# A change to a kernel

A Trainium2 kernel in Tile. Each change is traced through the code before it is run; then its result is given, and at the end why.

## The inputs

From the reference program:

~~~python
D_MODEL = 2048
BATCH = 1
SEQ = 256
DEPTH = 1
S5_WIDTH = D_MODEL // 2
S5_GROUP = 16
S5_GROUPS = S5_WIDTH // S5_GROUP
S5_STATE = 64
S5_DT_MIN = 0.001
S5_DT_MAX = 0.1
DN_HEADS = 8
DN_DK = 128
DN_DV = 128
DN_QK_WIDTH = DN_HEADS * DN_DK
DN_V_WIDTH = DN_HEADS * DN_DV
DN_CONV = 4
DN_CHUNK = 64
DN_DT_MIN = 0.001
DN_DT_MAX = 0.1
FFN_DIM = 5632
FFN_CONV = 3
NORM_EPS = 1e-6
OFF_U = S5_WIDTH
OFF_QKV = OFF_U + 2 * DN_QK_WIDTH + DN_V_WIDTH
OFF_Z = OFF_QKV + DN_V_WIDTH
OFF_BETA = OFF_Z + DN_HEADS
OFF_ALPHA = OFF_BETA + DN_HEADS
OFF_GS = OFF_ALPHA + D_MODEL
N_IN = OFF_GS + D_MODEL
SPLITS = [OFF_U, OFF_QKV, OFF_Z, OFF_BETA, OFF_ALPHA, OFF_GS]
kernel_name = "hybrid_s5_gdn_convffn"
~~~

The reference program's inputs, by name, type and shape:

~~~text
x: float32 [1, 256, 2048]
mix_norm_w: float32 [1, 2048]
w_in: float32 [1, 2048, 9232]
s5_log_dt: float32 [1, 64]
s5_a_re: float32 [1, 64, 64]
s5_a_im: float32 [1, 64, 64]
s5_b_re: float32 [1, 64, 64, 16]
s5_b_im: float32 [1, 64, 64, 16]
s5_c_re: float32 [1, 64, 16, 64]
s5_c_im: float32 [1, 64, 16, 64]
s5_d: float32 [1, 1024]
s5_glu_w: float32 [1, 1024, 4096]
dn_conv_w: float32 [1, 4, 3072]
dn_a_log: float32 [1, 8]
dn_dt_bias: float32 [1, 8]
dn_norm_w: float32 [1, 128]
dn_proj_w: float32 [1, 1024, 2048]
w_out: float32 [1, 2048, 2048]
ffn_norm_w: float32 [1, 2048]
ffn_up: float32 [1, 2048, 11264]
ffn_conv_w: float32 [1, 3, 11264]
ffn_down: float32 [1, 5632, 2048]
final_norm_w: float32 [2048]
~~~

## The kernel

This version passes the check below. Parts that the changes do not touch are left out, as marked.

~~~python
import math
from contextlib import ExitStack
import numpy as np
import concourse.bass as bass
import concourse.tile as tile
from concourse import mybir
from concourse._compat import with_exitstack
F32 = mybir.dt.float32
F32R = mybir.dt.float32r
AF = mybir.ActivationFunctionType
ALU = mybir.AluOpType
AX = mybir.AxisListType
PSUM = bass.MemoryType.PSUM
T = 256
D = 2048
KD = D // 128
S5W = 1024
NCT = S5W // 128
NQ = 32
M2 = T // 2
H = 8
DK = 128
FF = 5632
NFF = FF // 128
EPS = 1e-6
MAGIC = 1.5 * 2.0 ** 23
TWO_PI = 2.0 * math.pi
# ... lines 28 to 30 left out
PI_IN = 3.1415925
TURN = 6.2831850
RATES = (1.5, 0.7, 1.0, 3.0)
EVAC = 2500
WARM = 8
NORM = (2.3, 2.0)
STEPS = (2, 4, 5, 3)
_C = {}
def _consts():
    cols = []
    off = 0
    def add(name, a):
        nonlocal off
        _C[name] = (off, off + a.shape[1])
        off += a.shape[1]
        cols.append(a.astype(np.float32))
    p = np.arange(128)
    r = p % 64
    par = p // 64
    c = np.arange(64)
    same = par[:, None] == par[None, :]
    add("ident", np.eye(128))
    add("e4", (p % 32 == 0)[:, None])
    add("sel", (p[:, None] % 16 == np.arange(16)[None, :]) & (p[:, None] < 32))
    first = off
    add("pw", np.stack([np.full(128, 0.5)] * 4 + [np.full(128, -0.5)] * 4, 1))
    add("i2", (r[:, None] == c[None, :]))
    add("neg", np.where(c[None, :] >= r[:, None], 0.0, -1e30))
    add("m1", ((r[:, None] % 2 == 0) & (c[None, :] == r[:, None] + 1)))
# ... lines 60 to 67 left out
    add("same", same)
    return first, second, np.ascontiguousarray(np.concatenate(cols, 1))
NCONST_A, NCONST_B, _CONST = _consts()
_W = (128, 9, 264, 96)
COLS = [(sum(_W[:i]), sum(_W[:i + 1])) for i in range(4)]
NCOL_A, NCOL_B, NCOL = (COLS[i][1] for i in (1, 2, 3))
def f32(ap):
    return ap.bitcast(F32)
@with_exitstack
def hybrid_trunk(ctx: ExitStack, tc: tile.TileContext, x, x_t, cols, s5_bc, w_in, s5_glu_w, dn_a_log, dn_dt_bias,
                 dn_proj_w, w_out, ffn_up, ffn_down, final_norm_w, consts, out):
    nc = tc.nc
    V, A, G, PE, SP = nc.vector, nc.scalar, nc.gpsimd, nc.tensor, nc.sync
    x, out = x[0], out[0]
    w_in, glu_w, dn_proj_w, w_out = w_in[0], s5_glu_w[0], dn_proj_w[0], w_out[0]
    ffn_up, ffn_down = ffn_up[0], ffn_down[0]
    base = ctx.enter_context(tc.tile_pool(name="base", bufs=1))
    wp = ctx.enter_context(tc.tile_pool(name="wp", bufs=2))
    ev = ctx.enter_context(tc.tile_pool(name="ev", bufs=2))
    pmm = ctx.enter_context(tc.tile_pool(name="pmm", bufs=4, space=PSUM))
    paux = ctx.enter_context(tc.tile_pool(name="paux", bufs=4, space=PSUM))
    def place(pool, n):
        G.memset(pool.tile([128, n], F32, name="place")[:, :1], 0.0)
    def aux():
        return paux.tile([128, 512], F32, tag="aux", name="aux")
    recent = {}
    extra = []
    turn = [0]
    ahead = []
    def load(w, kc, kk, c0, ncol):
        wr = wp.tile([128, kk, ncol], F32, tag="wr", name="wr", bufs=3)
        with tc.high_priority(offset=3000):
            SP.dma_start(wr, w[kc * 128:(kc + kk) * 128, c0:c0 + ncol].rearrange("(k p) c -> p k c", p=128))
        return wr
    def load_split(w, kc, kk, c0, ncol):
        wr = ahead.pop(0) if ahead else load(w, kc, kk, c0, ncol)
        parts = []
        hk = kk // 2
        for i in range(2):
            turn[0] += 1
            pool = extra[0] if extra and turn[0] % 6 >= 4 else wp
            nb = 2 if pool is not wp else 4
            wh = pool.tile([128, hk, ncol], F32R, tag="wh", name="wh", bufs=nb)
            wl = pool.tile([128, hk, ncol], F32R, tag="wl", name="wl", bufs=nb)
            with tc.high_priority(offset=2000):
                A.copy(wh, wr[:, i * hk:(i + 1) * hk])
                recent["split"] = V.tensor_tensor(wl, wr[:, i * hk:(i + 1) * hk], f32(wh), op=ALU.subtract)
            parts.append((wh, wl))
        return [(h[:, k], l[:, k]) for h, l in parts for k in range(hk)]
    def bank():
        return pmm.tile([128, 512], F32, tag="mm", name="mm")
    def stream(w, kt, c0, ncol, acts, on_tile, first_ct=None, halves=True, bank=bank):
        nt = ncol // 128
        ct0 = c0 // 128 if first_ct is None else first_ct
        kk = min(kt, 1024 // ncol)
        ps = [bank() for _ in range(nt)]
        for kc in range(0, kt, kk):
            for k, (wh, wl) in enumerate(load_split(w, kc, kk, c0, ncol)):
                kg = kc + k
                first, last = kg == 0, kg == kt - 1
                for j in range(nt):
                    cs = slice(j * 128, (j + 1) * 128)
                    if halves:
                        PE.matmul(ps[j], wh[:, cs], acts[:, kg, :], start=first, stop=False)
                    else:
                        PE.matmul(ps[j][:, :T], wh[:, cs], acts[:, kg, :T], start=first, stop=False)
                        PE.matmul(ps[j][:, :T], wh[:, cs], acts[:, kg, T:], start=False, stop=False)
                    recent["mm"] = PE.matmul(ps[j][:, :T], wl[:, cs], acts[:, kg, :T], start=False, stop=last)
            yield
        for j in range(nt):
            on_tile(ct0 + j, ps[j])
    def stream_tok(w, kt, c0, acts, on_block, col0=None, tail=0):
        ps = [bank() for _ in range(2)]
        def mms(kc, wt, h, out=None, cols=slice(0, 512), first=False):
            out = ps[h] if out is None else out
            for k, (wh, wl) in enumerate(wt):
                kg = kc + k
                hi = acts[:, kg, 128 * h:128 * (h + 1)]
                lo = acts[:, kg, T + 128 * h:T + 128 * (h + 1)]
                PE.matmul(out, hi, wh[:, cols], start=(kg == 0 or (first and k == 0)), stop=False)
                PE.matmul(out, hi, wl[:, cols], start=False, stop=False)
                PE.matmul(out, lo, wh[:, cols], start=False, stop=(kg == kt - 1))
        c = c0 if col0 is None else col0
        late = []
        for kc in range(0, kt, 2):
# ... lines 153 to 162 left out
        if not tail:
            on_block(c, 1, ps[1])
            return
        rest = bank()[:, :256]
        for kc, wt in late[-2:]:
            mms(kc, wt, 1, ps[1][:, :256], slice(0, 256))
        for kc, wt in late[-2:]:
            mms(kc, wt, 1, rest, slice(256, 512), kc == late[-2][0])
        on_block(c, 1, ps[1][:, :256])
        on_block(c + 256, 1, ps[1][:, 256:], rest)
    def evac(ps, dst):
        tmp = ev.tile([128, T], F32, tag="evt", name="evt")
        A.copy(tmp, ps[:, T:])
        V.tensor_tensor(dst, ps[:, :T], tmp, op=ALU.add)
    def split(src, hi, lo):
        A.copy(hi, src)
        V.tensor_tensor(lo, src, f32(hi), op=ALU.subtract)
    def chain(*gens):
        for g in gens:
            yield from g
    def blocks(w, kt, c0, c1, acts, on_tile, first_ct=None, halves=True):
        for c in range(c0, c1, 256):
            yield from stream(w, kt, c, 256, acts, on_tile,
                              None if first_ct is None else first_ct + (c - c0) // 128, halves)
    def blocks_tok(w, kt, c0, c1, acts, on_block):
        for c in range(c0, c1, 512):
            yield from stream_tok(w, kt, c, acts, on_block, c - c0)
    later = []
    def defer(steps, f):
        later.append([steps, f])
    def drive(main, aux_gen=None, rate=1.0):
        acc = 0.0
        for _ in main:
            due = [e for e in later if e[0] <= 1]
            later[:] = [[n - 1, f] for n, f in later if n > 1]
            for _, f in due:
                f()
            if aux_gen is not None:
                acc += rate
                while acc >= 1.0:
                    acc -= 1.0
                    next(aux_gen, None)
    def drain(gen):
        for _ in gen:
            pass
    pcol = base.tile([128, NCOL_A], F32, name="pcol")
    cmix, cd = (pcol[:, a:b] for a, b in COLS[:2])
    cst = base.tile([128, NCONST_A], F32, name="cst")
    half_pi = base.tile([128, 1], F32, name="half_pi")
    mh = base.tile([128, 2], F32, name="mh")
    rs = base.tile([128, 2], F32, name="rs")
    rb = base.tile([128, T], F32, name="rb")
    hbuf = base.tile([128, KD, 2 * T], F32R, tag="h", name="h1")
    p1stack = ExitStack()
    p1 = p1stack.enter_context(tc.tile_pool(name="p1", bufs=1))
    xt = p1.tile([128, KD, T], F32, tag="g16a", name="xt")
    xv = x_t.rearrange("(k p) t -> p k t", p=128)
    def C(name):
        a, b = _C[name]
        return cst[:, a:b]
    ident = C("ident")
    V.memset(half_pi, math.pi / 2)
    V.memset(mh, -0.5)
    p2stack = ExitStack()
    p2 = p2stack.enter_context(tc.tile_pool(name="p2", bufs=1))
    kq = p2.tile([128, 2, 4, 4, 2, 64], F32, name="kq")
    vv = p2.tile([128, 4, 4, 2, 64], F32, name="vv")
    zt = p2.tile([128, 4, 4, 2, 64], F32, name="zt")
    ustack = ExitStack()
    u = ustack.enter_context(tc.tile_pool(name="up", bufs=1)).tile([128, NCT, 2, M2], F32, name="u")
    s5stack = ExitStack()
    s5 = s5stack.enter_context(tc.tile_pool(name="s5", bufs=1))
    prm = s5.tile([128, NCOL - NCOL_B], F32, name="prm")
    lr, li, ldt = prm[:, :32], prm[:, 32:64], prm[:, 64:96]
    with tc.high_priority(offset=10000):
        last = None
        def then(dst, src):
            nonlocal last
            if last is None:
                last = SP.dma_start(dst, src)
            else:
                with tc.issue_after(last.ins):
                    last = SP.dma_start(dst, src)
        def then_w(k, n=2):
            nonlocal last
            if n == 2:
                ahead.append(wp.tile([128, 2, 512], F32, tag="wr", name="wr", bufs=3))
            then(ahead[-1][:, k % 2:k % 2 + n], w_in[k * 128:(k + n) * 128, :512].rearrange("(k p) c -> p k c", p=128))
        ahead.append(wp.tile([128, 2, 512], F32, tag="wr", name="wr", bufs=3))
        then_w(0, 1)
        then(xt[:, 0:2], xv[:, 0:2])
        then(pcol, cols[:, :NCOL_A])
        then_w(1, 1)
        then(prm, cols[:, NCOL_B:])
        then(xt[:, 2:4], xv[:, 2:4])
        then_w(2)
# ... lines 259 to 263 left out
        then_w(8)
        then(cst, consts[:, :NCONST_A])
        then(xt[:, 12:16], xv[:, 12:16])
    scr0 = s5.tile([128, 4096], F32, tag="scr", name="scr0")
    pos = [0]
    def sl(n, *dims):
        a = scr0[:, pos[0]:pos[0] + n]
        pos[0] += n
        return a
    eb, dt, lrdt, mag, th = (sl(32) for _ in range(5))
    ones = zt.rearrange("p n h g s -> p (n h g s)")[:, :128]
    dg0 = zt.rearrange("p n h g s -> p (n h g s)")[:, 128:384]
# ... lines 276 to 279 left out
    G.tensor_tensor(dt, eb, ldt, op=ALU.pow)
    def split_x(k):
        w = cmix[:, 96 + k:97 + k]
        A.activation(hbuf[:, k, :T], xt[:, k], AF.Copy, scale=w)
        V.scalar_tensor_tensor(hbuf[:, k, T:], xt[:, k], w, f32(hbuf[:, k, :T]), op0=ALU.mult, op1=ALU.subtract)
    def warm_up():
        ps = aux()
        for _ in range(WARM):
            PE.matmul(ps[:, :128], ones, ones, start=True, stop=True)
    warm_up()
    def norm_x():
        ps = aux()
        for k in range(KD):
            split_x(k)
            if k % 2:
                A.activation(sqx[:, T * (k - 1):T * (k + 1)], xt[:, k - 1:k + 1].rearrange("p k t -> p (k t)"), AF.Square)
            if k == KD - 1:
                with tc.issue_after(recent["mm"].ins):
                    for i in range(KD):
                        r = slice(32 * (i % 4), 32 * (i % 4) + 32)
                        PE.matmul(ps[r, :T], ones[:, :32], sqx[:, T * i:T * (i + 1)], start=(i < 4), stop=(i >= KD - 4),
                                  skip_group_check=True, tile_position=(0, 32 * (i % 4)))
            if k == 5:
                V.tensor_tensor(lrdt, lr, dt, op=ALU.mult)
# ... lines 304 to 308 left out
        for _ in range(2):
            yield
        ps = aux()
        for h in range(2):
            PE.matmul(ps[:, h:h + 1], tot[:, 128 * h:128 * (h + 1)], C("e4"), start=True, stop=True)
        with tc.high_priority(offset=1000):
            V.tensor_scalar(rs, ps[:, :2], 1.0 / D, EPS, op0=ALU.mult, op1=ALU.add)
            recent["rs"] = G.tensor_tensor(rs, rs, mh, op=ALU.pow)
        for _ in range(3):
            yield
        with tc.high_priority(offset=1000):
            for h in range(2):
                A.activation(dg0[:, 128 * h:128 * (h + 1)], ident, AF.Copy, scale=rs[:, h:h + 1])
        ps = aux()
        PE.matmul(ps[:, :T], ones, dg0, start=True, stop=True)
        recent["rb"] = A.copy(rb, ps[:, :T])
        while not waiting:
            yield
        for ct, ps in waiting:
            on_u(ct, ps)
        yield
    bx = s5.tile([128, NCT, 2, 2, 128], F32, name="bx")
    ct_ = s5.tile([128, 4, NCT, 128], F32, name="ct")
    ht = s5.tile([128, NCT, 128], F32, name="ht")
    lo_t = s5.tile([128, NQ, 16], F32, name="lo_t")
    hi_t = s5.tile([128, NQ, 8], F32, name="hi_t")
    col = s5.tile([128, 5, NQ], F32, name="col")
    us = s5.tile([128, NCT, 2, M2], F32, name="us")
    def s5_prep():
        bn = s5.tile([128, 2, NQ, 16], F32, tag="X", name="bn")
        SP.dma_start(bn.rearrange("p i q h -> p i (q h)"), s5_bc[:, :2])
        n0, hl, ll = sl(32), sl(32), sl(32)
        V.tensor_scalar(n0, th, 1.0 / TWO_PI, MAGIC, op0=ALU.mult, op1=ALU.add)
        V.tensor_scalar(n0, n0, MAGIC, None, op0=ALU.subtract)
        V.scalar_tensor_tensor(hl, n0, -C1, th, op0=ALU.mult, op1=ALU.add)
        V.scalar_tensor_tensor(hl, n0, -C2, hl, op0=ALU.mult, op1=ALU.add)
        V.tensor_scalar(ll, n0, -C3, None, op0=ALU.mult)
        yield
        hk, nk, lk, ang = (sl(256).rearrange("p (j q) -> p j q", j=8) for _ in range(4))
        for j in range(8):
            V.tensor_scalar(hk[:, j], hl, float(2 ** j), None, op0=ALU.mult)
            V.tensor_scalar(lk[:, j], ll, float(2 ** j), None, op0=ALU.mult)
        yield
        V.tensor_scalar(nk, hk, 1.0 / TWO_PI, MAGIC, op0=ALU.mult, op1=ALU.add)
        V.tensor_scalar(nk, nk, MAGIC, None, op0=ALU.subtract)
        V.scalar_tensor_tensor(hk, nk, -C1, hk, op0=ALU.mult, op1=ALU.add)
        V.scalar_tensor_tensor(hk, nk, -C2, hk, op0=ALU.mult, op1=ALU.add)
        yield
        V.scalar_tensor_tensor(lk, nk, -C3, lk, op0=ALU.mult, op1=ALU.add)
        V.tensor_tensor(ang, hk, lk, op=ALU.add)
        V.tensor_scalar(ang, ang, PI_IN, -PI_IN, op0=ALU.min, op1=ALU.max)
        yield
        ab, sn, cs, sh = (sl(32) for _ in range(4))
        V.scalar_tensor_tensor(ab, ang[:, 0], -1.0, ang[:, 0], op0=ALU.mult, op1=ALU.max)
        with tc.issue_after(recent["rb"].ins):
            A.activation(sn, ang[:, 0], AF.Sin)
        A.activation(cs, ab, AF.Sin, bias=half_pi, scale=-1.0)
        A.activation(sh, ang[:, 0], AF.Sin, scale=0.5)
        tn = nk
        V.tensor_scalar(tn, ang, 1.0 / TWO_PI, None, op0=ALU.mult)
        for tab, j0, nb in ((lo_t, 1, 4), (hi_t, 5, 3)):
            V.memset(tab[:, :, 0:1], 0.0)
            for k in range(nb):
                n = 2 ** k
                V.tensor_tensor(tab[:, :, n:2 * n], tab[:, :, :n], tn[:, j0 + k, :, None].to_broadcast([128, NQ, n]), op=ALU.add)
            wrap = sl(NQ * 2 ** nb).rearrange("p (q n) -> p q n", q=NQ)
            V.tensor_scalar(wrap, tab, MAGIC, None, op0=ALU.add)
            V.tensor_scalar(wrap, wrap, MAGIC, None, op0=ALU.subtract)
            V.tensor_tensor(tab, tab, wrap, op=ALU.subtract)
            yield
        ar, ai, m2, cr, ci = (col[:, i, :] for i in range(5))
        yield
        with tc.issue_after(recent["split"].ins):
            V.tensor_tensor(ar, mag, cs, op=ALU.mult)
            V.tensor_tensor(ai, mag, sn, op=ALU.mult)
            V.tensor_tensor(m2, mag, mag, op=ALU.mult)
            nr, t0, den = sl(32), sl(32), sl(32)
            V.tensor_tensor(t0, sh, sh, op=ALU.mult)
            V.scalar_tensor_tensor(t0, t0, 2.0, mag, op0=ALU.mult, op1=ALU.mult)
            V.scalar_tensor_tensor(nr, mag, -1.0, t0, op0=ALU.add, op1=ALU.subtract)
        V.tensor_tensor(den, lr, lr, op=ALU.mult)
        V.tensor_tensor(t0, li, li, op=ALU.mult)
        V.tensor_tensor(den, den, t0, op=ALU.add)
        V.reciprocal(den, den)
        yield
        V.tensor_tensor(cr, nr, lr, op=ALU.mult)
        V.tensor_tensor(t0, ai, li, op=ALU.mult)
        V.tensor_tensor(cr, cr, t0, op=ALU.add)
        V.tensor_tensor(cr, cr, den, op=ALU.mult)
        V.tensor_tensor(ci, ai, lr, op=ALU.mult)
        V.tensor_tensor(t0, nr, li, op=ALU.mult)
        V.tensor_tensor(ci, ci, t0, op=ALU.subtract)
        V.tensor_tensor(ci, ci, den, op=ALU.mult)
        yield
        t1 = s5.tile([128, NQ, 16], F32, tag="tmp", name="t1", bufs=2)
        t2 = s5.tile([128, NQ, 16], F32, tag="tmp", name="t2", bufs=2)
        def cmul(o, i, f_re, f_im):
            fr = f_re[:, :, None].to_broadcast([128, NQ, 16])
            fi = f_im[:, :, None].to_broadcast([128, NQ, 16])
            V.tensor_tensor(t1, i[0], fr, op=ALU.mult)
            V.tensor_tensor(t2, i[1], fi, op=ALU.mult)
            V.tensor_tensor(o[0], t1, t2, op=ALU.subtract)
            yield
            V.tensor_tensor(t1, i[0], fi, op=ALU.mult)
            V.tensor_tensor(t2, i[1], fr, op=ALU.mult)
            V.tensor_tensor(o[1], t1, t2, op=ALU.add)
            yield
        bni = [bn[:, i] for i in range(2)]
        bbi = [sl(512).rearrange("p (q h) -> p q h", q=NQ) for _ in range(2)]
        yield from cmul(bbi, bni, cr, ci)
        yield from cmul(bni, bbi, ar, ai)
        bm = p1.tile([128, 2, NQ, 2, 2, 16], F32, tag="g16a", name="bm")
        with tc.issue_after(recent["rs"].ins):
            G.memset(bm, 0.0)
        for i in range(2):
            for e, src in enumerate((bni[i], bbi[i])):
                for r in range(2):
                    A.copy(bm[64 * r:64 * r + 64, i, :, e, r, :], src[64 * r:64 * r + 64])
        for _ in range(STEPS[0]):
            yield
        for c in range(NCT):
            ps = aux()
            for s in range(2):
                for i in range(2):
                    o = 256 * s + 128 * i
                    PE.transpose(ps[:, o:o + 128], bm[:, i, 4 * c + 2 * s:4 * c + 2 * s + 2].rearrange("p q e r h -> p (q e r h)"), ident)
            A.copy(bx[:, c].rearrange("p s i n -> p (s i n)"), ps)
            if c % 2:
                yield
        cn = s5.tile([128, 2, NQ, 16], F32, tag="tab", name="cn")
        SP.dma_start(cn.rearrange("p i q h -> p i (q h)"), s5_bc[:, 2:])
        G.memset(ct_[:, :2], 0.0)
        for i in range(2):
            for r in range(2):
                A.activation(ct_[64 * r:64 * r + 64, i].rearrange("p c (q r h) -> p (c q) r h", q=4, r=2)[:, :, r], cn[64 * r:64 * r + 64, i],
                             AF.Copy, scale=1.0 - 2.0 * i)
        yield
        cv = [ct_[:, i].rearrange("p c (q s) -> p (c q) s", q=4) for i in range(4)]
        for q0 in range(0, NQ, 16):
            q = slice(q0, q0 + 16)
            t1 = s5.tile([128, 16, 32], F32, tag="tmp", name="t1", bufs=2)
            t2 = s5.tile([128, 16, 32], F32, tag="tmp", name="t2", bufs=2)
            fr = ar[:, q, None].to_broadcast([128, 16, 32])
            fi = ai[:, q, None].to_broadcast([128, 16, 32])
            V.tensor_tensor(t1, cv[0][:, q], fr, op=ALU.mult)
            V.tensor_tensor(t2, cv[1][:, q], fi, op=ALU.mult)
            V.tensor_tensor(cv[2][:, q], t1, t2, op=ALU.add)
            yield
            V.tensor_tensor(t1, cv[1][:, q], fr, op=ALU.mult)
            V.tensor_tensor(t2, cv[0][:, q], fi, op=ALU.mult)
            V.tensor_tensor(cv[3][:, q], t1, t2, op=ALU.subtract)
            yield
        G.memset(ht, 0.0)
        ps = aux()
        for c in range(NCT):
            for pr in range(4):
                q = 4 * c + pr
                for i in range(2):
                    PE.matmul(ps[32 * pr:32 * pr + 32, 32 * c:32 * c + 32],
                              bm[:, i, q, 1].rearrange("p r h -> p (r h)"), cv[i][:, q],
                              start=(i == 0), stop=(i == 1), tile_position=(0, 32 * pr))
        for pr in range(4):
            A.copy(ht[32 * pr:32 * pr + 32, :, 32 * pr:32 * pr + 32],
                   ps[32 * pr:32 * pr + 32, :256].rearrange("p (c s) -> p c s", c=NCT))
        yield
    def s5_tile(c):
        scr = s5.tile([128, 4, 1024], F32, tag="scr", name="scr")
        av, bv, zv, wv = (scr[:, i, :].rearrange("p (q i m) -> p q i m", q=4, i=2) for i in range(4))
        tab = s5.tile([128, 2, 4, M2], F32, tag="tab", name="tab")
        tn = s5.tile([128, 4, 8, 16], F32, tag="tmp", name="tn", bufs=2)
        rn = s5.tile([128, 4, 8, 16], F32, tag="tmp", name="rn", bufs=2)
        q4 = slice(4 * c, 4 * c + 4)
        V.tensor_tensor(tn, hi_t[:, q4, :, None].to_broadcast([128, 4, 8, 16]),
                        lo_t[:, q4, None, :].to_broadcast([128, 4, 8, 16]), op=ALU.add)
        V.tensor_scalar(rn, tn, MAGIC, None, op0=ALU.add)
        V.scalar_tensor_tensor(tn, rn, MAGIC, tn, op0=ALU.subtract, op1=ALU.subtract)
        A.activation(rn, tn, AF.Abs)
        A.activation(tab[:, 0].rearrange("p q m -> p (q m)"), rn.rearrange("p q a b -> p (q a b)"), AF.Sin,
                     bias=half_pi, scale=-TURN)
        A.activation(tab[:, 1].rearrange("p q m -> p (q m)"), tn.rearrange("p q a b -> p (q a b)"), AF.Sin, scale=-TURN)
        yield
        pss = [aux() for _ in range(2)]
        for s in range(2):
            for i in range(2):
                for b in range(2):
                    rows = slice(64 * b, 64 * b + 64)
                    PE.matmul(pss[b][:, 256 * s + 128 * i:256 * s + 128 * i + 128], bx[rows, c, s, i, :], us[rows, c, s, :],
                              start=True, stop=True)
        for b in range(2):
            pv = pss[b].rearrange("p (s i m) -> p s i m", s=2, i=2)
            V.tensor_tensor(av[:, b::2], pv, tab[:, 0, b::2, None, :].to_broadcast([128, 2, 2, M2]), op=ALU.mult)
            V.tensor_tensor(bv[:, b::2], pv, tab[:, 1, b::2, None, :].to_broadcast([128, 2, 2, M2]), op=ALU.mult)
            yield
        V.tensor_tensor(zv[:, :, 0], av[:, :, 0], bv[:, :, 1], op=ALU.add)
        V.tensor_tensor(zv[:, :, 1], av[:, :, 1], bv[:, :, 0], op=ALU.subtract)
        yield
        for pr in range(4):
            m2 = col[:, 2, 4 * c + pr:4 * c + pr + 1].to_broadcast([128, M2])
            for i in range(2):
                V.tensor_tensor_scan(wv[:, pr, i], m2, zv[:, pr, i], 0.0, ALU.mult, ALU.add)
            if pr % 2:
                yield
        X = s5.tile([128, 2, 4, M2 + 1], F32, tag="X", name="X")
        G.memset(X[:, :, :, 0:1], 0.0)
        V.tensor_tensor(av, wv, tab[:, 0, :, None, :].to_broadcast([128, 4, 2, M2]), op=ALU.mult)
        yield
        V.tensor_tensor(bv, wv, tab[:, 1, :, None, :].to_broadcast([128, 4, 2, M2]), op=ALU.mult)
        yield
        V.tensor_tensor(X[:, 0, :, 1:], av[:, :, 0], bv[:, :, 1], op=ALU.subtract)
        V.tensor_tensor(X[:, 1, :, 1:], bv[:, :, 0], av[:, :, 1], op=ALU.add)
        yield
        ps = aux()
        for e in range(2):
            for i in range(3 - e):
                for pr in range(4):
                    r = slice(32 * pr, 32 * pr + 32)
                    if i < 2:
                        lhs, rhs = ct_[:, (2 if e == 0 else 0) + i, c, r], X[:, i, pr, e:e + M2]
                    else:
                        lhs, rhs = ht[:, c, r], u[:, c, 0, :]
                    PE.matmul(ps[r, M2 * e:M2 * (e + 1)], lhs, rhs, start=(i == 0), stop=(i == 2 - e),
                              skip_group_check=True, tile_position=(0, 32 * pr))
        uc = u[:, c].rearrange("p e m -> p (e m)")
        V.scalar_tensor_tensor(uc, uc, cd[:, c:c + 1], ps[:, :T], op0=ALU.mult, op1=ALU.add)
        yield
    def s5_all():
        yield from s5_prep()
        for c in range(NCT):
            yield from s5_tile(c)
    def on_u(ct, ps):
        with tc.high_priority(offset=EVAC):
            V.tensor_tensor(u[:, ct].rearrange("p e m -> p m e"), ps[:, :T].rearrange("p (m e) -> p m e", e=2),
                            rb.rearrange("p (m e) -> p m e", e=2), op=ALU.mult)
        if ct % 4 == 3:
            cs = slice(ct - 3, ct + 1)
            for s in range(2):
                for b in range(2):
                    for e in range(2):
                        pr = 2 * s + b
                        G.dma_start(us[64 * b + 32 * e:64 * b + 32 * e + 32, cs, s, :], u[32 * pr:32 * pr + 32, cs, e, :])
    waiting = []
    def on_u_late(ct, ps):
        waiting.append((ct, ps))
    def chunked(t, hd):
        return t[:, :, hd % 4, hd // 4, :]
    def by_chunk(ap):
        return ap.rearrange("p (n s) -> p n s", n=4)
    def on_qkv(ct, ps):
        c = ct - 8
        pad = ev.tile([128, 3 + T], F32, tag="pad", name="pad")
        G.memset(pad[:, :3], 0.0)
        with tc.high_priority(offset=EVAC):
            V.tensor_tensor(pad[:, 3:], ps[:, :T], rb, op=ALU.mult)
        acc = ev.tile([128, T], F32, tag="cacc", name="cacc")
        A.activation(acc, pad[:, 3:], AF.Copy, scale=cmix[:, 72 + c:73 + c])
        for k in (2, 1, 0):
            V.scalar_tensor_tensor(acc, pad[:, k:k + T], cmix[:, 24 * k + c:24 * k + c + 1], acc, op0=ALU.mult, op1=ALU.add)
        A.activation(chunked(kq[:, 1 - c // 8] if c < 16 else vv, c % 8), by_chunk(acc), AF.Silu)
    def on_z(ct, ps):
        tmp = ev.tile([128, T], F32, tag="evt", name="evt")
        with tc.high_priority(offset=EVAC):
            V.tensor_tensor(tmp, ps[:, :T], rb, op=ALU.mult)
        A.activation(chunked(zt, ct - 32), by_chunk(tmp), AF.Silu)
    nx = norm_x()
    for _ in range(4):
        next(nx)
    s5g = chain(nx, s5_all())
    drive(stream(w_in, KD, 0, 512, hbuf, on_u_late, halves=False), nx, NORM[0])
    drive(stream(w_in, KD, 512, 256, hbuf, on_u, halves=False, bank=aux), s5g, NORM[1])
    drive(stream(w_in, KD, 768, 256, hbuf, on_u, halves=False), s5g, RATES[0])
    drive(blocks(w_in, KD, 1024, 4096, hbuf, on_qkv, halves=False), s5g, RATES[1])
    drive(blocks(w_in, KD, 4096, 5120, hbuf, on_z, halves=False), s5g, RATES[2])
    g1 = p1.tile([128, 2, D], F32, tag="g16a", name="g1")
    def gate(dst):
        def f(c0, h, ps):
            recent["sig"] = A.activation(dst[:, h, c0:c0 + 512], ps, AF.Sigmoid, scale=rs[:, h:h + 1])
        return f
    drive(blocks_tok(w_in, KD, 5136, 7184, hbuf, gate(g1)), s5g, RATES[2])
    drain(s5g)
    s5stack.close()
    rstack = ExitStack()
    rp_ = rstack.enter_context(tc.tile_pool(name="rp", bufs=1, side="right"))
    ys5 = rp_.tile([128, NCT, 2 * T], F32R, name="ys5")
    ydn = rp_.tile([128, H, 2 * T], F32R, name="ydn")
    g2 = rp_.tile([128, 2, D], F32, name="g2")
    place(rp_, 24)
    with tc.issue_after(recent["sig"].ins):
        for c in range(NCT):
            y = ev.tile([128, T], F32, tag="cacc", name="yg")
# ... lines 598 to 600 left out
    dn = p2stack.enter_context(tc.tile_pool(name="dn", bufs=1))
    gt = dn.tile([128, 16], F32, name="gt")
    bt = dn.tile([128, 16], F32, name="bt")
    eg = dn.tile([128, 4, 16], F32, name="eg")
    neg_eg = dn.tile([128, 16], F32, name="neg_eg")
    dtab = dn.tile([128, 16, 64], F32, name="dtab")
    st = dn.tile([128, 2, 4, 128], F32, name="st")
    cst2 = dn.tile([128, NCONST_B - NCONST_A], F32, name="cst2")
    sums = dn.tile([128, 4, 128], F32, tag="vn", name="sums")
    same = ev.tile([128, 128], F32, tag="pad", name="same")
    vec = dn.tile([128, 2, H], F32, name="vec")
    SP.dma_start(cst2, consts[:, NCONST_A:NCONST_B])
    SP.dma_start(sums.rearrange("p i n -> p (i n)"), consts[:, NCONST_B:NCONST_B + 512])
    SP.dma_start(same, consts[:, NCONST_B + 512:])
    SP.dma_start(vec[:, 0], dn_a_log[0:1].to_broadcast([128, H]))
    SP.dma_start(vec[:, 1], dn_dt_bias[0:1].to_broadcast([128, H]))
    def K(name):
        a, b = _C[name]
        return cst2[:, a - NCONST_A:b - NCONST_A]
    def stream_ba():
        ps = bank()
        wr = wp.tile([128, KD, 16], F32, tag="wr", name="wr", bufs=3)
        SP.dma_start(wr, w_in[:, 5120:5136].rearrange("(k p) c -> p k c", p=128))
        for kc in range(0, KD, 4):
            wb = wp.tile([128, 4, 128], F32R, tag="wh", name="wb", bufs=4)
            G.memset(f32(wb[:, :, 32:]), 0.0)
            split(wr[:, kc:kc + 4], wb[:, :, :16], wb[:, :, 16:32])
            for k in range(4):
                PE.matmul(ps, wb[:, k, :], hbuf[:, kc + k, :], start=(kc + k == 0), stop=(kc + k == KD - 1))
            yield
        recent["ba"] = ps
    def decays(ps):
        bap = ev.tile([128, T], F32, tag="cacc", name="bap")
        A.copy(bap[:32], ps[:32, T:])
        V.tensor_tensor(bap[:32], ps[:32, :T], bap[:32], op=ALU.add)
        V.tensor_tensor(bap[:32], bap[:32], rb[:32], op=ALU.mult)
        for _ in range(STEPS[1]):
            yield
        na = dn.tile([128, 1, H], F32, name="na")
        A.activation(na[:, 0], vec[:, 0], AF.Exp)
        pt = aux()
        for n in range(4):
            for g in range(2):
                PE.matmul(pt[64 * g:64 * g + 64, 16 * n:16 * (n + 1)], bap[:32, 64 * n:64 * n + 64], C("sel")[:32], start=True, stop=True)
        pv = pt[:, :64].rearrange("p (n s e) -> p n s e", n=4, s=2)
        w = dn.tile([128, 16, 4, H], F32, tag="o", name="w")
        xa, m, ab, e, s, s2, p, t, b = (w[:, i] for i in range(9))
        A.activation(b, pv[:, :, 0, :], AF.Exp, scale=-1.0)
        V.tensor_scalar(b, b, 1.0, None, op0=ALU.add)
        V.tensor_tensor(xa, pv[:, :, 1, :], vec[:, 1:2].to_broadcast([128, 4, H]), op=ALU.add)
        V.tensor_scalar(m, xa, 0.0, None, op0=ALU.max)
        V.scalar_tensor_tensor(ab, xa, -1.0, xa, op0=ALU.mult, op1=ALU.max)
        A.activation(e, ab, AF.Exp, scale=-1.0)
        V.tensor_scalar(t, e, 2.0, None, op0=ALU.add)
        V.reciprocal(t, t)
        V.tensor_tensor(s, e, t, op=ALU.mult)
        V.tensor_tensor(s2, s, s, op=ALU.mult)
# ... lines 658 to 660 left out
        V.scalar_tensor_tensor(p, p, 1.0, s, op0=ALU.add, op1=ALU.mult)
        V.scalar_tensor_tensor(m, p, 2.0, m, op0=ALU.mult, op1=ALU.add)
        g4, b4 = (a.rearrange("p (n h) -> p n h", n=4) for a in (gt, bt))
        for g in range(2):
            r, hs = slice(64 * g, 64 * g + 64), slice(4 * g, 4 * g + 4)
            V.reciprocal(b4[r], b[r, :, hs])
            V.scalar_tensor_tensor(g4[r], m[r, :, hs], -1.0, na[r, :, hs].to_broadcast([64, 4, 4]), op0=ALU.mult, op1=ALU.mult)
        for _ in range(STEPS[2]):
            yield
        pc = aux()
        for i in range(4):
            PE.matmul(pc[:, 16 * i:16 * (i + 1)], sums[:, i, :], gt, start=True, stop=True)
        gc = dn.tile([128, 16], F32, name="gc")
        A.activation(eg.rearrange("p i n -> p (i n)"), pc[:, :64], AF.Exp)
        V.tensor_copy(gc, pc[:, :16])
        V.tensor_scalar(neg_eg, eg[:, 0], -1.0, None, op0=ALU.mult)
        for q in range(2):
            gb = gc[:, 8 * q:8 * q + 8, None].to_broadcast([128, 8, 64])
            dg = dn.tile([128, 8, 64], F32, tag="vs", name="dg", bufs=2)
            V.tensor_tensor(dg, K("i2")[:, None, :].to_broadcast([128, 8, 64]), gb, op=ALU.mult)
            yield
            pd = aux()
            PE.matmul(pd, same, dg.rearrange("p h c -> p (h c)"), start=True, stop=True)
            t = dn.tile([128, 8, 64], F32, tag="o", name="t")
            V.tensor_tensor(t, pd.rearrange("p (h c) -> p h c", h=8), gb, op=ALU.subtract)
            V.tensor_tensor(t, t, K("neg")[:, None, :].to_broadcast([128, 8, 64]), op=ALU.add)
            A.activation(dtab[:, 8 * q:8 * q + 8], t, AF.Exp)
    def h4(ap):
        return ap.rearrange("p (h c) -> p h c", h=4)
    def bc4(ap, n):
        return ap[:, :, None].to_broadcast([ap.shape[0], 4, n])
    def cat(ap):
        return ap.rearrange("p h c -> p (h c)")
    held = {}
    rows = [slice(64 * g, 64 * g + 64) for g in range(2)]
    tbs = [dn.tile([128, 4, 128], F32, name=f"tb{i}") for i in range(2)]
    xbs = [dn.tile([128, 4, 128], F32, name=f"xb{i}") for i in range(3)]
    for t in tbs + xbs:
        G.memset(t, 0.0)
    def dn_pre(n):
        i4 = slice(4 * n, 4 * n + 4)
        sm = dn.tile([128, 6, 8], F32, tag="sm", name="sm", bufs=4)
        ssq, rp, brk, f_ = (sm[:, i] for i in range(4))
        ke = dn.tile([128, 4, 128], F32, tag="ke", name="ke", bufs=3)
        for i in range(2):
            ps = aux()
            for h in range(4):
                PE.transpose(ps[:, 128 * h:128 * (h + 1)], kq[:, i, n, h].rearrange("p g s -> p (g s)"), ident)
            sq = ev.tile([128, 128], F32, tag="pad", name="sq")
            for h in range(4):
# ... lines 711 to 714 left out
        V.tensor_scalar(ssq, ssq, EPS, None, op0=ALU.add)
# ... lines 716 to 718 left out
        yield
        ps = aux()
        for h in range(4):
            for g in range(2):
                PE.matmul(ps[64 * g:64 * g + 64, 128 * h:128 * (h + 1)], kq[:, 0, n, h, g], kq[:, :, n, h, g],
                          start=True, stop=True)
        par = n % 2
        tb, xb = tbs[par], xbs[n % 3]
        at = dn.tile([128, 4, 64], F32, tag="at", name="at", bufs=3)
        tm = dn.tile([128, 4, 64], F32, tag=f"nm{par}", name="tm")
# ... lines 729 to 735 left out
        def cb(name):
            return K(name)[:, None, :].to_broadcast([128, 4, 64])
        def transpose_nm():
            xm = ev.tile([128, 4, 64], F32, tag="cacc", name="xm")
            V.transpose(cat(xm), cat(nm))
            for g in range(2):
                A.copy(xb[rows[g], :, 64 * g:64 * g + 64], xm[rows[g]])
        def even(t, b):
            return t.rearrange("p h (j t b) -> p h j t b", t=2, b=b)[:, :, :, 0]
        def mm(lhs, rhs):
            ps = aux()
            for h in range(4):
                PE.matmul(ps[32 * h:32 * h + 32, :128], lhs[:, h], rhs[:, h], start=True, stop=True, tile_position=(0, 32 * h))
            return ps[:, :128]
        def turned(t):
            ps = aux()
            PE.transpose(ps[:, :128], t, ident)
            return ps[:, :128]
        def evens(b):
            ne = dn.tile([128, 4, 32], F32, tag=f"pm{par}", name="ne")
            A.copy(ne.rearrange("p h (j b) -> p h j b", b=b), even(nm, b))
            return ne
        xm = ev.tile([128, 4, 64], F32, tag="cacc", name="xm")
        V.tensor_tensor(xm, tm, cb("m1"), op=ALU.mult)
        V.tensor_tensor(xm, cb("i2"), xm, op=ALU.subtract)
        nm = dn.tile([128, 4, 64], F32, tag=f"nm{par}", name="nm")
# ... lines 762 to 765 left out
        for b in (2, 4, 8, 16, 32):
# ... lines 767 to 770 left out
            pt = ev.tile([128, 128], F32, tag="evt", name="pt")
# ... lines 772 to 774 left out
            pm = dn.tile([128, 4, 32], F32, tag=f"pm{par}", name="pm")
            A.copy(cat(pm), turned(pt))
            yield
            if b < 32:
                qt = ev.tile([128, 128], F32, tag="evt", name="qt")
# ... lines 780 to 795 left out
        vs = dn.tile([128, 4, 128], F32, tag="vs", name="vs", bufs=2)
        ps = aux()
# ... lines 798 to 802 left out
    def dn_loop(n):
        sm, ke, at, xb, vs = held.pop(n)
        brk = sm[:, 2]
        o = dn.tile([128, 4, 128], F32, tag="o", name="o") if n < 3 else tbs[0]
        vn = dn.tile([128, 4, 128], F32, tag="vn", name="vn")
# ... lines 808 to 823 left out
        ps = aux()
# ... lines 825 to 841 left out
        ps = aux()
# ... lines 843 to 854 left out
    def dn_out(n, sm, o, y):
        f_, so, tt = (sm[:, i] for i in range(3, 6))
        sq = ev.tile([128, 128], F32, tag="pad", name="sq")
# ... lines 858 to 863 left out
        for _ in range(STEPS[3]):
# ... lines 865 to 868 left out
        ps = aux()
        for h in range(4):
            PE.transpose(ps[:, 128 * h:128 * (h + 1)], o[:, h, :], ident)
        if y is None:
            y = dn.tile([128, 4, 128], F32, tag="vn", name="y")
# ... lines 874 to 878 left out
    def together(*gens):
        gens = list(gens)
        while gens:
            gens = [g for g in gens if next(g, StopIteration) is not StopIteration]
            for _ in range(3):
                yield
    def dn_loops():
        for n in range(4):
            while n not in held:
                yield
            yield from dn_loop(n)
    outs = []
    def dn_outs():
        while not outs:
            yield
        yield from outs.pop()
    def dn_all():
        yield from together(chain(dn_pre(0), dn_pre(2)), chain(dn_pre(1), dn_pre(3)), dn_loops(), dn_outs())
    def on_a(c0, h, ps):
        g = g1[:, h, c0:c0 + 512]
        V.tensor_tensor(g, g, ps, op=ALU.mult)
    def on_b(c0, h, ps):
        tmp = ev.tile([128, 512], F32, tag="wide", name="wide", bufs=1)
        A.activation(tmp, ps, AF.Sigmoid)
        g = g1[:, h, c0:c0 + 512]
        V.tensor_tensor(g, g, tmp, op=ALU.mult)
# ... lines 905 to 910 left out
    mgp = p1stack.enter_context(tc.tile_pool(name="mgp", bufs=1))
    place(mgp, 112)
    mg = mgp.tile([128, KD, 2 * T], F32R, name="mg")
    def on_dp(c0, h, ps):
        g, m = g2[:, h, c0:c0 + 512], g1[:, h, c0:c0 + 512]
        V.tensor_tensor(g, g, ps, op=ALU.mult)
        V.tensor_tensor(m, m, g, op=ALU.add)
        def turn_over():
            pt = aux()
            for j in range(4):
                PE.transpose(pt[:, 128 * j:128 * (j + 1)], g1[:, h, c0 + 128 * j:c0 + 128 * (j + 1)], ident)
            c = c0 // 128
            split(h4(pt), mg[:, c:c + 4, 128 * h:128 * (h + 1)], mg[:, c:c + 4, T + 128 * h:T + 128 * (h + 1)])
        defer(1 + h, turn_over)
    drive(blocks_tok(dn_proj_w, 8, 0, D, ydn, on_dp))
    rstack.close()
    fs = ctx.enter_context(tc.tile_pool(name="fs", bufs=1, side="right"))
    x1 = fs.tile([128, 2, D], F32, name="x1")
    h2 = base.tile([128, KD, 2 * T], F32R, tag="h", name="h2")
    ssx = fs.tile([128, 2, 5], F32, name="ssx")
    rr = fs.tile([128, 5], F32, name="rr")
    r2b = fs.tile([128, T], F32, name="r2b")
    ones = fs.tile([128, 128], F32, name="ones")
    fnw = fs.tile([128, D], F32, name="fnw")
    cff = fs.tile([128, 3, 88], F32, name="cff")
    sqs = fs.tile([128, 512], F32, name="sqs")
# ... lines 937 to 940 left out
    def residual(c0, h, ps, rest=None):
        n = ps.shape[1]
        b = c0 // 512 + c0 % 512 // 256
        xs = x1[:, h, c0:c0 + n]
        V.tensor_tensor(xs, ps, xs, op=ALU.add)
        if rest is not None:
            V.tensor_tensor(xs, rest, xs, op=ALU.add)
        A.activation(sqs[:, :n], xs, AF.Square, accum_out=ssx[:, h, b:b + 1])
        return xs
    def on_out(c0, h, ps):
        residual(c0, h, ps)
        def turn_over():
            pt = aux()
            for j in range(4):
                PE.transpose(pt[:, 128 * j:128 * (j + 1)], x1[:, h, c0 + 128 * j:c0 + 128 * (j + 1)], ident)
            for j in range(4):
                ct = c0 // 128 + j
                w = cmix[:, 112 + ct:113 + ct]
                hi = h2[:, ct, 128 * h:128 * (h + 1)]
                A.activation(hi, pt[:, 128 * j:128 * (j + 1)], AF.Copy, scale=w)
                V.scalar_tensor_tensor(h2[:, ct, T + 128 * h:T + 128 * (h + 1)], pt[:, 128 * j:128 * (j + 1)], w, f32(hi), op0=ALU.mult, op1=ALU.subtract)
        defer(1 + h if c0 < D - 512 else 1, turn_over)
    def token_scale(h):
        V.tensor_reduce(rr[:, h:h + 1], ssx[:, h, :4], axis=AX.X, op=ALU.add)
        V.tensor_scalar(rr[:, h:h + 1], rr[:, h:h + 1], 1.0 / D, EPS, op0=ALU.mult, op1=ALU.add)
        G.tensor_tensor(rr[:, 2 + h:3 + h], rr[:, h:h + 1], mh[:, :1], op=ALU.pow)
    for c in range(0, D, 512):
        drive(stream_tok(w_out, KD, c, mg, on_out))
    dg = fs.tile([128, 2, 128], F32, name="dg")
    def scale_all():
        for h in range(2):
            token_scale(h)
        for h in range(2):
            V.tensor_scalar(dg[:, h, :], ident, rr[:, 2 + h:3 + h], None, op0=ALU.mult)
    def spread():
        pt = aux()
        PE.matmul(pt[:, :T], ones, dg.rearrange("p h c -> p (h c)"), start=True, stop=True)
        V.tensor_copy(r2b, pt[:, :T])
# ... lines 979 to 981 left out
    fl = ctx.enter_context(tc.tile_pool(name="fl", bufs=1))
    place(fl, 112)
    ac = fl.tile([128, NFF, 2 * T], F32R, name="ac")
    def conv3(ct, ps, dst):
        pad = ev.tile([128, 3 + T], F32, tag="pad", name="pad")
        G.memset(pad[:, :2], 0.0)
        tmp = ev.tile([128, T], F32, tag="evt", name="evt")
        evac(ps, tmp)
        V.tensor_tensor(pad[:, 2:2 + T], tmp, r2b, op=ALU.mult)
        A.activation(dst, pad[:, 2:2 + T], AF.Copy, scale=cff[:, 2, ct:ct + 1])
        for k in (1, 0):
            V.scalar_tensor_tensor(dst, pad[:, k:k + T], cff[:, k, ct:ct + 1], dst, op0=ALU.mult, op1=ALU.add)
    sil = {}
    def on_up(ct, ps):
        if ct < NFF:
            a = fl.tile([128, T], F32, tag="upa", name="upa", bufs=4)
            conv3(ct, ps, a)
            A.activation(a, a, AF.Silu)
            sil[ct] = a
        else:
            v = ev.tile([128, T], F32, tag="cacc", name="upv")
            conv3(ct, ps, v)
            V.tensor_tensor(v, sil.pop(ct - NFF), v, op=ALU.mult)
            split(v, ac[:, ct - NFF, :T], ac[:, ct - NFF, T:])
# ... lines 1006 to 1011 left out
    def on_down(c0, h, ps, rest=None):
# ... lines 1013 to 1038 left out
_INS = ["x", "x_t", "cols", "s5_bc", "w_in", "s5_glu_w", "dn_a_log", "dn_dt_bias", "dn_proj_w", "w_out", "ffn_up",
# ... lines 1040 to 1042 left out
    def by_row(v):
        return v.reshape(-1, 128).T
    def by_pair(v):
        return v.reshape(NQ, 128).T
    def by_state(v):
        return v.reshape(NQ, 2, 64, 16).transpose(1, 2, 0, 3).reshape(128, 1, NQ * 16)
# ... lines 1049 to 1059 left out
def kernel(**inputs):
# ... lines 1061 to 1066 left out
    for name, a in lay_out(inputs).items():
        arrays[f"in_{name}_dram"] = a
        args.append(nc.dram_tensor(f"in_{name}_dram", a.shape, _mybir.dt.from_np(a.dtype), kind="ExternalInput").ap())
    args.append(nc.dram_tensor("out_0_dram", (1, T, D), F32, kind="ExternalOutput").ap())
# ... lines 1071 to 1075 left out
~~~

## The check

Each version is built for the chip and then run in the instruction-level simulator with its race detector on. The run must end, and the outputs must be finite and agree with the reference within bounds. A version can fail by a data race, a semaphore race, a deadlock, NaN or inf, wrong values, a read of memory that it has not written, or a refusal by the build. The simulator fills memory that was never written with NaN and refuses most reads of bytes that still belong to an earlier tile. Tile gives a tile its slot at its first write; tiles of one tag take their slots in the order in which the code first writes them, while other ready work may be reordered; a deadlock over slots is found when the kernel is built.

## Change 1, to the kernel above

~~~diff
--- before.py
+++ after.py
@@ -327,16 +327,25 @@
         for ct, ps in waiting:
             on_u(ct, ps)
         yield
-    bx = s5.tile([128, NCT, 2, 2, 128], F32, name="bx")
+    bx = s5.tile([128, NCT, 2, 2, 64], F32, name="bx")
+    i2 = s5.tile([128, 64], F32, name="i2")
     ct_ = s5.tile([128, 4, NCT, 128], F32, name="ct")
     ht = s5.tile([128, NCT, 128], F32, name="ht")
     lo_t = s5.tile([128, NQ, 16], F32, name="lo_t")
     hi_t = s5.tile([128, NQ, 8], F32, name="hi_t")
     col = s5.tile([128, 5, NQ], F32, name="col")
     us = s5.tile([128, NCT, 2, M2], F32, name="us")
+    def units():
+        for s in range(2):
+            for b in range(2):
+                for r in range(2):
+                    o = 32 * (2 * b + (r ^ s))
+                    yield s, b, r, slice(o, o + 32), slice(64 * r, 64 * r + 64)
     def s5_prep():
         bn = s5.tile([128, 2, NQ, 16], F32, tag="X", name="bn")
         SP.dma_start(bn.rearrange("p i q h -> p i (q h)"), s5_bc[:, :2])
+        a, b = _C["i2"]
+        SP.dma_start(i2, consts[:, a:b])
         n0, hl, ll = sl(32), sl(32), sl(32)
         V.tensor_scalar(n0, th, 1.0 / TWO_PI, MAGIC, op0=ALU.mult, op1=ALU.add)
         V.tensor_scalar(n0, n0, MAGIC, None, op0=ALU.subtract)
@@ -414,27 +423,28 @@
             V.tensor_tensor(o[1], t1, t2, op=ALU.add)
             yield
         bni = [bn[:, i] for i in range(2)]
-        bbi = [sl(512).rearrange("p (q h) -> p q h", q=NQ) for _ in range(2)]
-        yield from cmul(bbi, bni, cr, ci)
-        yield from cmul(bni, bbi, ar, ai)
-        bm = p1.tile([128, 2, NQ, 2, 2, 16], F32, tag="g16a", name="bm")
+        bt2 = p1.tile([128, 2, 2, NQ, 2, 16], F32, tag="g16a", name="bt2")
+        ab2, bm = bt2[:, 0], bt2[:, 1]
+        bbi = [ab2[:, i, :, 1] for i in range(2)]
         with tc.issue_after(recent["rs"].ins):
             G.memset(bm, 0.0)
+        yield from cmul(bbi, bni, cr, ci)
+        yield from cmul([ab2[:, i, :, 0] for i in range(2)], bbi, ar, ai)
         for i in range(2):
-            for e, src in enumerate((bni[i], bbi[i])):
-                for r in range(2):
-                    A.copy(bm[64 * r:64 * r + 64, i, :, e, r, :], src[64 * r:64 * r + 64])
+            for r in range(2):
+                A.copy(bm[64 * r:64 * r + 64, i, :, r, :], bbi[i][64 * r:64 * r + 64])
         for _ in range(STEPS[0]):
             yield
-        for c in range(NCT):
+        for c in range(0, NCT, 2):
             ps = aux()
-            for s in range(2):
+            pv = ps.rearrange("p (c s i n) -> p c s i n", c=2, s=2, i=2)
+            for cc in range(2):
                 for i in range(2):
-                    o = 256 * s + 128 * i
-                    PE.transpose(ps[:, o:o + 128], bm[:, i, 4 * c + 2 * s:4 * c + 2 * s + 2].rearrange("p q e r h -> p (q e r h)"), ident)
-            A.copy(bx[:, c].rearrange("p s i n -> p (s i n)"), ps)
-            if c % 2:
-                yield
+                    for s, b, r, rows, cols in units():
+                        PE.matmul(pv[rows, cc, s, i], ab2[cols, i, 4 * (c + cc) + 2 * s + b].rearrange("p e h -> p (e h)"), i2[cols], start=True, stop=True,
+                                  tile_position=(64 * r, rows.start))
+            A.copy(bx[:, c:c + 2].rearrange("p c s i n -> p (c s i n)"), ps)
+            yield
         cn = s5.tile([128, 2, NQ, 16], F32, tag="tab", name="cn")
         SP.dma_start(cn.rearrange("p i q h -> p i (q h)"), s5_bc[:, 2:])
         G.memset(ct_[:, :2], 0.0)
@@ -465,7 +475,7 @@
                 q = 4 * c + pr
                 for i in range(2):
                     PE.matmul(ps[32 * pr:32 * pr + 32, 32 * c:32 * c + 32],
-                              bm[:, i, q, 1].rearrange("p r h -> p (r h)"), cv[i][:, q],
+                              bm[:, i, q].rearrange("p r h -> p (r h)"), cv[i][:, q],
                               start=(i == 0), stop=(i == 1), tile_position=(0, 32 * pr))
         for pr in range(4):
             A.copy(ht[32 * pr:32 * pr + 32, :, 32 * pr:32 * pr + 32],
@@ -488,12 +498,10 @@
         A.activation(tab[:, 1].rearrange("p q m -> p (q m)"), tn.rearrange("p q a b -> p (q a b)"), AF.Sin, scale=-TURN)
         yield
         pss = [aux() for _ in range(2)]
-        for s in range(2):
-            for i in range(2):
-                for b in range(2):
-                    rows = slice(64 * b, 64 * b + 64)
-                    PE.matmul(pss[b][:, 256 * s + 128 * i:256 * s + 128 * i + 128], bx[rows, c, s, i, :], us[rows, c, s, :],
-                              start=True, stop=True)
+        for i in range(2):
+            for s, b, r, rows, cols in units():
+                PE.matmul(pss[b][cols, 256 * s + 128 * i:256 * s + 128 * i + 128], bx[rows, c, s, i, :], us[rows, c, s, :],
+                          start=True, stop=True, tile_position=(rows.start, 64 * r))
         for b in range(2):
             pv = pss[b].rearrange("p (s i m) -> p s i m", s=2, i=2)
             V.tensor_tensor(av[:, b::2], pv, tab[:, 0, b::2, None, :].to_broadcast([128, 2, 2, M2]), op=ALU.mult)
@@ -544,8 +552,9 @@
             for s in range(2):
                 for b in range(2):
                     for e in range(2):
-                        pr = 2 * s + b
-                        G.dma_start(us[64 * b + 32 * e:64 * b + 32 * e + 32, cs, s, :], u[32 * pr:32 * pr + 32, cs, e, :])
+                        for r in range(2):
+                            o, i = 32 * (2 * b + (r ^ s)) + 16 * e, 32 * (2 * s + b) + 16 * r
+                            G.dma_start(us[o:o + 16, cs, s, :], u[i:i + 16, cs, e, :])
     waiting = []
     def on_u_late(ct, ps):
         waiting.append((ct, ps))
~~~

### Trace

1. The hunks, in order.
- Hunk 1: `bx` shrinks to [128, 8, 2, 2, 64]. New tile `i2` [128, 64] in `s5`, filled by an SP DMA. New generator `units()` yields (s, b, r, rows, cols).
- Hunk 2: `bt2` [128, 2, 2, 32, 2, 16], tag `g16a`, replaces `bm` and the scratch `bbi`. The memset moves ahead of `cmul`. 32 transposes become 128 tiled matmuls into `aux()` banks.
- Hunk 3: the `ht` matmul reads `bm[:, i, q]`.
- Hunk 4: `s5_tile` uses K=32, M=64 tiled matmuls into `pss[b]`.
- Hunk 5: the `us` DMAs become 16-partition pieces at permuted rows.

2. `units()` by hand, `o = 32 * (2 * b + (r ^ s))`:
- (0,0,0): rows 0:32, cols 0:64. (0,0,1): rows 32:64, cols 64:128.
- (0,1,0): 64:96, 0:64. (0,1,1): 96:128, 64:128.
- (1,0,0): 32:64, 0:64. (1,0,1): 0:32, 64:128.
- (1,1,0): 96:128, 0:64. (1,1,1): 64:96, 64:128.

For each s the four row groups cover all 128 partitions once.

3. `i2`. `_C["i2"]` is 64 columns wide, `r[:, None] == c[None, :]` with `r = p % 64`, so each 64-partition half is an identity. The DMA writes the whole tile before its first read in the matmul. The names `a, b` are local; `b` is rebound in the later loop and used nowhere else in `s5_prep`.

4. Space. `bt2` holds 2·2·32·2·16·4 = 16384 bytes, the same as the old `bm` and as `xt` (16·256·4). `bx` falls from 16 KiB to 8 KiB, and `i2` adds 256 bytes. The total shrinks. One `sl(512)` pair goes, so `scr0` is used less.

5. Slot of `g16a` (bufs=1). Does the earlier first write of `bt2` close a cycle? It needs `xt` released; the printed readers of `xt` are `split_x` and the squares in `norm_x`, which `chain(nx, s5_all())` traces in full before `s5_prep`. The memset stays behind `recent["rs"]`, itself downstream of those readers. VectorE's `cmul` now waits on the slot too, but no printed reader of `xt` waits on `cmul`. Parts of `norm_x` are left out. `g1` takes the slot after the `ht` matmuls, as before. `bn` (tag `X`) is released earlier. No cycle appears.

6. Who writes `bt2`? The first `cmul` writes `ab2[:, i, :, 1]` for both i from `bni`; the second writes `ab2[:, i, :, 0]` from `bbi`. So e=0 is A·B̄ and e=1 is B̄, as in the old `enumerate((bni[i], bbi[i]))`. All of `ab2` is written on 128 partitions. `bm` is zeroed, then its diagonal blocks `bm[64r:64r+64, i, :, r, :]` are copied. Hunk 3 reads `bm[:, i, q]` as [128, (r h)] = 32 columns, equal to the old `bm[:, i, q, 1]`. That read is covered and unchanged in value.

7. Values of `bx`. Out `pv[rows, cc, s, i]` is [32, 64]; lhsT `ab2[cols, i, q]` is [64, (e h)=32], contiguous; rhs `i2[cols]` is [64, 64]. K=64, M=32, N=64. `tile_position=(64 * r, rows.start)` matches the operands' start partition and the output's start partition. Result: `bx[o + 16e + h, c, s, i, n]` is the coefficient of group r of pair q = 4c+2s+b at state n. First trip c=0: q from 0 to 7; last trip c=6: q up to 4·7+3 = 31. Each bank's 512 columns are (cc, s, i, n) = 2·2·2·64, all partitions written per step 2, so `A.copy(bx[:, c:c + 2]..., ps)` reads no unwritten element. Each matmul is `start=True, stop=True`, so cleared bits lose no sum.

8. Values of `us`. `us[32(2b + (r^s)) + 16e + h, c, s]` comes from `u[32(2s+b) + 16r + h, c, e]`. For s=0, b=0, e=1, r=1: o = 48, i = 16. For s=1, b=1, e=1, r=0: o = 112, i = 96. This is row order (e, h) inside the group, the same as `bx`. Every 16-row block is written once per s. The destinations are disjoint and DMA partitions come from dim 0. The count rises from 8 to 16 DMAs per call.

9. Values in `s5_tile`. lhsT `bx[rows, c, s, i, :]` is [32, 64], rhs `us[rows, c, s, :]` is [32, 128], out `pss[b][cols, ...]` is [64, 128] on partitions 64r, the layout (r, state) that `tab` expects. Columns 256s+128i are as before. The arithmetic equals the old block-diagonal product. Whether the builder takes 64×32 and 32×64 tiles, the Trainium skill does not say beyond that tiling to 64×64 and 32×32 exists and that positions must match start partitions, which they do.

10. Row tiles and banks in `s5_prep`. Removed: full-array transposes, one row tile. Added: row tile r=0 (array rows 0–63) and r=1 (rows 64–127) both write the single bank `ps`. The Trainium skill, page "PSUM — Partial Sum Buffer", quotes that different row tiles cannot access the same PSUM bank at the same time and that software must synchronise them; it also reports a measured collision for two row tiles on one bank × quadrant. Is the quadrant shared? Quadrant 0 is written by (0,0,0) with r=0, the first matmul, and by (1,0,1) with r=1, the sixth. Between them on the queue: no wait. The fourth matmul (r=1, quadrant 3) and the seventh (r=0, quadrant 3) are three apart. Across i: (1,1,1) r=1 quadrant 2 is last, and (0,1,0) r=0 quadrant 2 comes third in the next i. The XOR keeps immediate neighbours on different quadrants, yet every quadrant receives both row tiles.

11. Does anything order them? The page "TensorE: Matmul & The Clock Gate" states matmuls start and end in program order, but that those on different row groups run concurrently, a few nanoseconds apart. Start order therefore does not keep the fourth from being in flight when the seventh starts. Matmuls four and seven occupy array tiles (64, 96) and (0, 96): different row tiles, same column tile, so the seventh must share the output quadrant with the fourth. The fifth, tile (0,32), and sixth, tile (64,0), reuse no tile of the fourth. Tile gives two TensorE writes queue order only, which does not suffice across row tiles of one tiling mode on one bank × quadrant of a PSUM tile. All sixteen per cc write one tile `ps`; no semaphore lies between. The conflict is open.

12. Row tiles in `s5_tile`. The old code gave row tile b its own bank `pss[b]`. Now `pss[0]` gets row tiles 0, 32, 32, 0. Partitions 0:64 are written by row tile 0 (unit 0,0,0) and row tile 32 (unit 1,0,0), four matmuls apart; the same holds for `pss[1]` with row tiles 64 and 96. The separation the passing code kept is gone: a second instance of the same conflict.

13. Weighing. Values, coverage, space and slots close in steps 3 to 9. Unordered TensorE writes from different row tiles into one bank × quadrant remain, on every schedule, first in the `s5_prep` matmul loop at c=0, later in every `s5_tile`. A refusal by the build of these tile shapes or of the bank sharing is possible but is not shown by printed lines. The forecast is a PSUM bank conflict reported as a data race.

Verdict before the run: it fails with a data race (chance of passing: 30 in 100).

### Result

The version failed with a data race.

~~~text
PsumBankConflict: PSUM bank conflict (core 0): PE WRITE(aux_1072) and the earlier PE WRITE(aux_1072) both use PSUM bank 5, partitions 32-63, and nothing orders them: the earlier instruction is PE instruction #533 and engine PE is only synchronized with PE instructions through #483. PSUM collision: two Tensor Engine matmuls from different row tiles (stationary operands at SBUF partitions 64 and 0, tiling mode 64x32) write the same PSUM bank quadrant (partitions 32-63 and 32-63) without ordering. The PE array runs different row tiles of one tiling mode concurrently; on trn2 this is NRT error 1004 (PSUM_COLLISION) at 4 or more fp32 columns per matmul and silently wrong sums at 1-2 columns.
Prior Instruction I-1074 :  PE Matmult out=[dt.float32@aux_1072_set+16384:[[512, 32], [1, 64]]] in=[dt.float32@i2_131_set+4096:[[64, 64], [1, 64]], dt.float32@bt2_776_set+262144:[[4096, 64], [1, 32]]] start_tensor_calc=True stop_tensor_calc=True tile_size=(64, 32) tile_position=(64, 32) 
Current Instruction I-1077 :  PE Matmult out=[dt.float32@aux_1072_set+16512:[[512, 32], [1, 64]]] in=[dt.float32@i2_131_set:[[64, 64], [1, 64]], dt.float32@bt2_776_set+64:[[4096, 64], [1, 32]]] start_tensor_calc=True stop_tensor_calc=True tile_size=(64, 32) tile_position=(0, 32) 
~~~

## Trying a fix

Steps 10 and 11 found this. In bank 5, partitions 32-63, I-1074 is unit (0,0,1) at row tile 64 and I-1077 is unit (1,0,0) at row tile 0. The `r ^ s` causes it, in step 12 too. A repair must give every bank quadrant one row tile.

~~~diff
--- before.py
+++ after.py
@@ -340,5 +340,5 @@
             for b in range(2):
                 for r in range(2):
-                    o = 32 * (2 * b + (r ^ s))
+                    o = 32 * (2 * b + r)
                     yield s, b, r, slice(o, o + 32), slice(64 * r, 64 * r + 64)
     def s5_prep():
@@ -554,5 +554,5 @@
                     for e in range(2):
                         for r in range(2):
-                            o, i = 32 * (2 * b + (r ^ s)) + 16 * e, 32 * (2 * s + b) + 16 * r
+                            o, i = 32 * (2 * b + r) + 16 * e, 32 * (2 * s + b) + 16 * r
                             G.dma_start(us[o:o + 16, cs, s, :], u[i:i + 16, cs, e, :])
     waiting = []
~~~

For both s, quadrant 2b+r in `s5_prep` now comes only from row tile 64r. In `s5_tile`, half r of `pss[b]` comes only from row tile 32(2b+r). `bx` and `us` keep matching rows, fully covered. Different row tiles still share a bank on different quadrants, which the message did not object to between the first two matmuls. Tile counts and space stay. A race or wrong value behind the first fault remains possible, but passing is likelier. Chance of passing: 84 in 100.

The patched version passed the check.

The pass confirms that the collision in `s5_prep` is gone and that the values hold with `us` and `bx` on the new rows; the patched version was not run on a chip. The patch cures the bank × quadrant fault without adding a wait. The sentence before the patch that a repair must give every bank quadrant one row tile was too strict: a wait between the two row tiles' matmuls would also order them. It gives up the XOR's spread: both values of s now use the same four array tiles, not eight. The `s5_tile` mend was not tested alone.

## Why change 1 failed

The rule comes from the message and from the Trainium skill, "PSUM — Partial Sum Buffer": unordered writes from different row tiles of one tiling mode into one bank × quadrant collide. On a chip such a collision at 64 fp32 columns is error 1004. The old transposes used the full array, and old `pss[b]` gave each row tile its own bank. Two row tiles still share a bank on different quadrants: the message's rule allows that, but the vendor sentence quoted on that page forbids it per bank.

The trace in hindsight. Steps 10 and 11 decided it, and both hold: both row tiles reach every quadrant of `ps`, and TensorE queue order does not separate them. They named the first/sixth and fourth/seventh pairs but not the pair reported, second and fifth, three apart on quadrant 1. The runs settle the doubt of steps 9 and 13: the build accepted the tile shapes and the shared bank. Step 12's fault in `s5_tile` was not reported by the first run; the patched version removes it. Step 5 rested partly on left-out lines of `norm_x`, as it said; no slot deadlock appeared at build. It also overstated one link: `recent["rs"]` follows the squares by data, but no printed line puts it after every reader of `xt` in `split_x`. What holds the first write of `bt2` back until those reads end is the release of the slot.

To carry over. When a change splits a matmul into tiles with `tile_position`, list for each PSUM bank and 32-partition quadrant which row tiles write it. Two row tiles of one tiling mode on one bank × quadrant need separate banks, separate quadrants, or a wait or an explicit drain between them, even with disjoint columns and other matmuls issued in between.
